# A change to a kernel

A Trainium2 kernel in raw Bass. Each change is traced through the code before it is run; then its result is given, and at the end why.

## The inputs

From the reference program:

~~~python
D_MODEL = 2048
BATCH = 1
SEQ = 256
DEPTH = 2
CHUNK = 64
N_A = DEPTH // 2
N_B = DEPTH - N_A
POOL_WINDOWS = (2, 4, 8, 16)
N_POOL_GROUPS = len(POOL_WINDOWS)
POOL_GC = D_MODEL // N_POOL_GROUPS
HEAD_DIM = 64
N_HEADS = D_MODEL // HEAD_DIM
KV_HEADS = N_HEADS // 8
GROUP = N_HEADS // KV_HEADS
WINDOW = 128
WIN_CHUNKS = WINDOW // CHUNK
ROT_DIM = HEAD_DIM // 4
ROPE_THETA = 500000.0
D_FF = ((8 * D_MODEL // 3 + 255) // 256) * 256
EPS = 1e-5
NEG = -1e30
kernel_name = "yoco_pool_swa_sink_hybrid"
_drawn_inputs = setup_inputs
def setup_inputs(seed: int = 0) -> dict:
    key = jax.random.key(seed)
    ks = jax.random.split(key, 16)
    f32 = jnp.float32
    D, F = D_MODEL, D_FF
    nrm = lambda k, shape, fan: jax.random.normal(k, shape, f32) * (fan ** -0.5)
    gain = lambda k, shape: 1.0 + 0.02 * jax.random.normal(k, shape, f32)
    return {
        "x": jax.random.normal(ks[0], (BATCH, SEQ, D), f32),
        "pool_norm": gain(ks[1], (N_A, D)),
        "pool_w": nrm(ks[2], (N_A, N_POOL_GROUPS, POOL_GC, POOL_GC), POOL_GC),
        "pool_b": 0.02 * jax.random.normal(ks[3], (N_A, N_POOL_GROUPS, POOL_GC), f32),
        "pool_scale": 0.5 + 0.1 * jax.random.normal(ks[4], (N_A, D), f32),
        "kv_norm": gain(ks[5], (D,)),
        "w_kv": nrm(ks[6], (D, 2 * KV_HEADS * HEAD_DIM), D),
        "attn_norm": gain(ks[7], (N_B, D)),
        "w_q": nrm(ks[8], (N_B, D, N_HEADS * HEAD_DIM), D),
        "sinks": jax.random.normal(ks[9], (N_B, N_HEADS), f32),
        "w_o": nrm(ks[10], (N_B, N_HEADS * HEAD_DIM, D), N_HEADS * HEAD_DIM),
        "ffn_norm": gain(ks[11], (DEPTH, D)),
        "w_gate": nrm(ks[12], (DEPTH, D, F), D),
        "w_up": nrm(ks[13], (DEPTH, D, F), D),
        "w_down": nrm(ks[14], (DEPTH, F, D), F),
        "final_norm": gain(ks[15], (D,)),
    }
def setup_inputs(seed=0):
    import zlib
    import numpy as np
    out = dict(_drawn_inputs(seed))
    spreads = {}
    factors = {'pool_norm': 5.41,
     'pool_b': 4.382,
     'kv_norm': 8.0,
     'attn_norm': 8.0,
     'sinks': 8.0,
     'ffn_norm': 2.925,
     'final_norm': 2.751}
    for name, (base, spread) in spreads.items():
        noise = np.random.default_rng([zlib.crc32(name.encode()), seed]).standard_normal(out[name].shape)
        drawn = base * np.exp(spread * noise) if base else spread * noise
        out[name] = __import__('jax').numpy.asarray(drawn.astype(out[name].dtype))
    for name, factor in factors.items():
        out[name] = (out[name] * factor).astype(out[name].dtype)
    return out
~~~

## The kernel

This version passes the check below. Parts that the changes do not touch are left out, as marked.

~~~python
from contextlib import ExitStack
import numpy as np
import concourse.bass as bass
from concourse import mybir
F32 = mybir.dt.float32
F32R = mybir.dt.float32r
ALU = mybir.AluOpType
ACT = mybir.ActivationFunctionType
AX_X = mybir.AxisListType.X
P = 128
D = 2048
S = 256
F = 5632
C = 512
T = S // P
KD = D // P
# ... lines 17 to 20 left out
CHUNK = 64
NCH = S // CHUNK
DH = 64
GROUPS = 4
HPG = 8
PAIRS = HPG // 2
ROT = DH // 4
# ... lines 28 to 36 left out
    for k0, a, b in loads:
        out += [(k0, a, 0), (k0 + a, b, a * C)]
    return out
UNITS_D = units_of(LOADS_D)
UNITS_F = units_of(LOADS_F)
UD, UF = len(UNITS_D), len(UNITS_F)
LAP_POOL = 0
LAP_GU = [1, 44]
LAP_DOWN = [23, 66]
LAP_KV = 35
LAP_Q = 36
LAP_O = 40
JOB_GU = [4, 39]
JOB_DOWN = [26, 61]
JOB_KV = 30
# ... lines 52 to 63 stand in the diff
G_POOL, G_FFN0, G_FFN1, G_KV, G_ATTN = range(5)
def trunk(nc, x, pool_w, pool_rows, w_kv, w_q, w_o, w_gate, w_up, w_down, final_norm,
          gain_cols, sink_rows, bands, rope, out):
    def rows(w):
        return w.rearrange("(k p) n -> p k n", p=P)
# ... lines 69 to 75 left out
    with ExitStack() as ctx:
        top = [(nc.sbuf_base + 31) // 32 * 32]
        def at(name, shape, dt, offset):
            return nc.alloc_sbuf_tensor_at(name, shape, dt, offset=offset)
# ... lines 80 to 87 left out
        xT_hi, o_xhi = place("xT_hi", [P, KD, S], F32R)
        xT_lo, o_xlo = place("xT_lo", [P, KD, S], F32R)
# ... lines 90 to 95 left out
        ident, _ = place("ident", [P, P], F32)
# ... lines 97 to 108 left out
        esink, _ = place("esink", [P, 2, PAIRS], F32)
        rsum, _ = place("rsum", [P, 2, PAIRS], F32)
        den, _ = place("den", [P, 2, PAIRS], F32)
        rden, _ = place("rden", [P, 2, PAIRS], F32)
        pT_hi, pT_lo = hT_hi[:, 0:KD, :], hT_lo[:, 0:KD, :]
        oT_hi, oT_lo = hT_hi[:, 0:KD, :], hT_lo[:, 0:KD, :]
        free_hi, free_lo = o_hi + 4 * KD * S, o_lo + 4 * KD * S
        xb = at("xb", [P, T, D], F32, free_hi)
        scale_b = at("scale_b", [P, D], F32, free_hi + 4 * T * D)
        bias_b = at("bias_b", [P, D], F32, free_lo)
        band = at("band", [P, len(WINDOWS), BANDW + P], F32, free_lo + 4 * D)
        band_r = at("band_r", [P, len(WINDOWS), BANDW + P], F32, free_lo + 4 * (D + 1088))
        vecs = at("vecs", [NBLK, 2, C], F32, o_hi)
        bprod = at("bprod", [NBLK, C], F32, o_hi + 4 * 2 * C)
        vec_r = at("vec_r", [NBLK, 2, 2, C], F32R, o_hi + 4 * 4 * C)
        pick = at("pick", [NBLK, NBLK, P], F32, free_lo + 4 * (D + 2 * 1088 + T * C))
# ... lines 125 to 136 stand in the diff
        xsq0 = at("xsq0", [P, D], F32, o_xlo)
        xsq1 = at("xsq1", [P, D], F32, o_xhi)
        hsq = at("hsq", [P, T, C], F32, top_ysc)
        gfin = at("gfin", [P, D], F32, o_xlo)
        res = at("res", [P, T, D], F32, o_xhi)
        assert top[0] <= nc.sbuf_usable_end, top[0] - nc.sbuf_usable_end
        acc = ctx.enter_context(nc.psum_tensor("acc", [P, 8, C], F32))
        BIAS_BANK = (4, 5, 2, 3)
        TURN, WORK = 4, 6
        def sem(name):
            return ctx.enter_context(nc.semaphore(name))
# ... lines 148 to 151 left out
        job_out = sem("job_out")
        t_full = [sem(f"t_full{b}") for b in range(2)]
        t_hi = [sem(f"t_hi{b}") for b in range(2)]
        t_free = [sem(f"t_free{b}") for b in range(2)]
# ... lines 156 to 178 left out
        mix_hi = sem("mix_hi")
        mix_free = sem("mix_free")
        ysc_done = sem("ysc_done")
        rope_step = sem("rope_step")
        kv_ready = sem("kv_ready")
        q_ready = sem("q_ready")
        s_full = sem("s_full")
        stat = sem("stat")
        sinkd_ready = sem("sinkd_ready")
        p_exp = sem("p_exp")
        den_step = sem("den_step")
        p_norm = sem("p_norm")
        tile0_done = sem("tile0_done")
        last_step = sem("last_step")
        res_ready = sem("res_ready")
        res_ready1 = sem("res_ready1")
        out_done = sem("out_done")
        def pair_bank(pair, t):
            return acc[:, bass.ds(2 * pair + t, 1), :].rearrange("p a n -> p (a n)")
        block = ctx.enter_context(nc.Block())
        @block.sync
        def _(sp):
            for t in range(T):
                for half in range(2):
                    cols = slice(half * D // 2, (half + 1) * D // 2)
                    sp.dma_start(h[:, t, cols], x_v[:, t, cols]).then_inc(x_in[2 * t + half], 16)
            sp.dma_start(band[:, :, :], bands).then_inc(band_in, 16)
            sp.dma_start(gains[:, :, :], gain_cols).then_inc(gains_in, 16)
            def load(lap, i, w, k0, tiles, col):
# ... lines 208 to 211 left out
                sp.dma_start(raw[:, slot, 0:tiles * C].rearrange("p (k n) -> p k n", k=tiles),
                             w[:, k0:k0 + tiles, bass.ds(col, C)]).then_inc(raw_in[slot], 16)
# ... lines 214 to 234 left out
            for n in range(0, 16, 2):
                job, i = O_FIRST[n]
# ... lines 237 to 251 left out
        def _(ac):
            def round_hi(lap, i, tiles, off, gain=None, k0=0):
                if i % 2 == 0:
                    ac.wait_ge(raw_in[(i // 2) % RING], 16 * (lap + i // 8 + 1))
                used = 8 * lap + i - RING + 1
                if not isinstance(used, int) or used > 0:
                    ac.wait_ge(unit_used, used)
                slot = raw[:, (i // 2) % RING, off:off + tiles * C]
                if gain is None:
                    nc.scalar.activation(w_hi[:, i % RING, 0:tiles * C], slot, ACT.Copy).then_inc(hi_ready, 1)
                    return
                for kk in range(tiles):
                    last = nc.scalar.activation(w_hi[:, i % RING, kk * C:(kk + 1) * C],
                                                slot[:, kk * C:(kk + 1) * C], ACT.Copy,
                                                scale=gains[:, gain, k0 + kk:k0 + kk + 1])
                last.then_inc(hi_ready, 1)
            def turn_hi(fill, dst, k, gain=None):
                for b in range(2):
                    ac.wait_ge(t_full[b], fill + 1)
# ... lines 271 to 274 left out
                    else:
                        for a in range(2):
                            kk = k + 2 * b + a
# ... lines 278 to 280 left out
            def mix_hi_part(g):
                for b in range(2):
                    ac.wait_ge(mix_full, 2 * g + b + 1)
                    for a in range(2):
                        kk = 4 * g + 2 * b + a
# ... lines 286 to 288 left out
            def squares(job, c, blk):
                ac.wait_ge(job_out, job + 1)
                for t in range(T):
                    if not isinstance(blk, int) or blk + t > 0:
                        ac.wait_ge(sq_done, 2 * blk + t)
                    else:
                        ac.wait_ge(warm, 1)
                    nc.scalar.activation(sqdump[:, :], hblk[:, t, :], ACT.Square,
                                         accum_out=sumsq[:, t, bass.ds(c, 1)]).then_inc(sq_done, 1)
            def root(n, t=None):
                cols = slice(0, T) if t is None else slice(t, t + 1)
                ac.wait_ge(total_ready, n + 1)
                nc.scalar.activation(rms[:, cols], total[:, cols], ACT.Sqrt, bias=eps[:, :],
                                     scale=1.0 / D).then_inc(rms_ready, 1)
            def gate_out(l, j):
                job = JOB_GU[l] + 2 * j
                ac.wait_ge(unit_used, 8 * (LAP_GU[l] + 2 * j) + UD)
                if isinstance(j, int):
                    ac.wait_ge(r_ready, 2 + 2 * l)
                    ac.wait_ge(h_stored, [4, 12][l])
                for t in range(T):
                    last = nc.scalar.activation(act[:, t, :], acc[:, 2 * (JOB_GU[l] % 2) + t, :], ACT.Silu,
                                                scale=r[:, t:t + 1])
                last.then_inc(job_out, 1)
            nc.scalar.dma_start(vecs[:, :, :], pool_rows).then_inc(scale_in, 16)
            ac.wait_ge(consts_ready, 1)
            nc.scalar.activation(sqdump[:, 0:1], eps[:, :], ACT.Sqrt).then_inc(warm, 1)
            ac.wait_ge(ident_ready, 2)
            nc.scalar.activation(pick_r[:, :, :], pick[:, :, :], ACT.Copy).then_inc(pick_ready, 1)
            ac.wait_ge(scale_in, 16)
            nc.scalar.activation(vec_r[:, 0, 0, :], vecs[:, 0, :], ACT.Copy).then_inc(vec_hi, 1)
            ac.wait_ge(bprod_ready, 1)
            nc.scalar.activation(vec_r[:, 1, 0, :], bprod[:, :], ACT.Copy).then_inc(vec_hi, 1)
            for t in range(T):
                ac.wait_ge(x_in[2 * t], 16)
# ... lines 324 to 326 left out
            for c in range(NBLK):
                ac.wait_ge(spread, c + 1)
                nc.scalar.activation(scale_b[:, c * C:(c + 1) * C], acc[:, c, :], ACT.Copy).then_inc(scale_ready, 1)
            def bias_out(c):
                ac.wait_ge(spread, NBLK + c + 1)
                nc.scalar.activation(bias_b[:, c * C:(c + 1) * C], acc[:, BIAS_BANK[c], :],
                                     ACT.Copy).then_inc(bias_ready, 1)
            ac.wait_ge(gains_in, 16)
# ... lines 335 to 346 left out
            def gate_up(l, j, first):
                lap = LAP_GU[l] + 2 * j
# ... lines 349 to 368 left out
            def down(l, b, first):
                lap = LAP_DOWN[l] + 3 * b
                for i, (k0, tiles, off) in enumerate(UNITS_F):
# ... lines 372 to 376 left out
                    if not first and i == 5:
                        if l == 0:
                            turn_hi(FILL_DOWN + b - 1, xT_hi, 4 * b - 4)
                        squares(JOB_DOWN[l] + b - 1, b - 1, BLK_DOWN[l] + b - 1)
            gate_up(0, 0, True)
            with ac.Fori(1, NFB) as j:
                gate_up(0, j, False)
            down(0, 0, True)
            with ac.Fori(1, NBLK) as b:
                down(0, b, False)
            def exps(item):
                g, n = item // NCH, item % NCH
                keys = CHUNK if n == 0 else 2 * CHUNK
                e = n % 2
# ... lines 391 to 397 stand in the diff
                                                acc[:, WORK + e, j * P:j * P + keys], ACT.Exp,
                                                bias=nmax[:, e, j:j + 1], scale=SCALE,
                                                accum_out=rsum[:, e, j:j + 1])
                last.then_inc(p_exp, 1)
            def q_out(job, dst):
                pair = job % 2
                for t in range(T):
# ... lines 405 to 433 stand in the diff
                    exps(NCH * g + 1)
                if s == 6:
                    prob_turn(g, 0)
                    exps(NCH * g + 2)
                if s == 7:
                    o_hi_part(g, 0)
                    exps(NCH * g + 3)
# ... lines 441 to 444 left out
            for i, (k0, tiles, off) in enumerate(UNITS_D):
                round_hi(LAP_KV, i, tiles, off, G_KV, k0)
                if i == 5:
                    turn_hi(FILL_DOWN + 3, xT_hi, 12)
# ... lines 449 to 451 left out
            for g in range(GROUPS):
                for i, (k0, tiles, off) in enumerate(UNITS_D):
                    round_hi(LAP_Q + g, i, tiles, off, G_ATTN, k0)
                    if i == 2:
                        ac.wait_ge(unit_used, 8 * (LAP_Q + g))
                        if g == 0:
                            ac.wait_ge(r_ready, 3)
                            for half, t in ((0, 1), (1, 0)):
# ... lines 460 to 473 stand in the diff
                        attention_step(g - 2, i + 5)
                    if g >= 1 and i >= 5:
                        attention_step(g - 1, i - 3)
            for n, (job, i) in enumerate(O_FIRST):
                k0, tiles, off = UNITS_D[i]
# ... lines 479 to 485 stand in the diff
                if n >= 5:
                    attention_step(3, n - 3)
            for b in range(2, NBLK):
                for i, (k0, tiles, off) in enumerate(UNITS_D):
                    round_hi(LAP_O + b, i, tiles, off)
                    c = {(2, 3): 0, (2, 6): 1, (3, 5): 2}.get((b, i))
                    if c is not None:
                        turn_hi(FILL_O + c, xT_hi, 4 * c, G_FFN1)
                        squares(JOB_O + c, c, BLK_O + c)
            gate_up(1, 0, True)
            with ac.Fori(1, NFB) as j:
                gate_up(1, j, False)
            ac.wait_ge(sq_done, 2 * BLK_DOWN[1])
            nc.scalar.activation(sqdump[:, 0:1], eps[:, :], ACT.Sqrt).then_inc(warm, 1)
            ac.wait_ge(warm, 2)
# ... lines 501 to 503 left out
            ac.wait_ge(h_stored, 4 * NBLK - 1)
            for t in range(T):
                root(4 + t, t)
                ac.wait_ge(r_ready, 5 + t)
                nc.scalar.activation(res[:, t, 0:2 * C], h[:, t, 0:2 * C], ACT.Copy,
                                     scale=r[:, t:t + 1]).then_inc(res_ready, 1)
        @block.vector
        def _(ve):
            def split_lo(lap, i, tiles, off, gain=None, k0=0):
                ve.wait_ge(hi_ready, 8 * lap + i + 1)
# ... lines 514 to 529 left out
            def turn_lo(fill_hi, dst, hi, k, gain=None):
                for b in range(2):
# ... lines 532 to 540 left out
                    last.then_inc(t_free[b], 1)
# ... lines 542 to 547 left out
            def pool_out(g):
# ... lines 549 to 559 left out
                last.then_inc(job_out, 1)
            def hblk_free(blk, fill):
                if fill is not None:
                    ve.wait_ge(t_full[1], fill + 1)
                ve.wait_ge(sq_done, 2 * blk)
                ve.wait_ge(h_stored, blk)
            def residual_out(pair, c, used, blk, fill):
# ... lines 567 to 571 left out
                last.then_inc(job_out, 1)
# ... lines 573 to 578 left out
            def up_out(l, j):
                job = JOB_GU[l] + 2 * j + 1
                pair = (JOB_GU[l] + 1) % 2
                ve.wait_ge(unit_used, 8 * (LAP_GU[l] + 2 * j) + 2 * UD)
                ve.wait_ge(job_out, job)
# ... lines 584 to 587 left out
                last.then_inc(job_out, 1)
# ... lines 589 to 624 left out
            def gate_up(l, j, first):
                lap = LAP_GU[l] + 2 * j
# ... lines 627 to 650 left out
            def down(l, b, first):
                lap = LAP_DOWN[l] + 3 * b
                for i, (k0, tiles, off) in enumerate(UNITS_F):
# ... lines 654 to 658 left out
                    if not first and i == 2:
                        pair = (JOB_DOWN[l] + b - 1) % 2
# ... lines 661 to 670 left out
            def row_stats(item):
                g, n = item // NCH, item % NCH
                keys = CHUNK if n == 0 else 2 * CHUNK
                e = n % 2
                heads = slice(PAIRS * g, PAIRS * (g + 1))
                ve.wait_ge(s_full, item + 1)
                nc.vector.reduce_max(mx[:, e, :], acc[:, WORK + e, :].rearrange("p (a k) -> p a k", a=PAIRS)[:, :, 0:keys],
                                     AX_X).then_inc(stat, 1)
                ve.wait_ge(stat, 2 * item + 1)
                nc.vector.scalar_tensor_tensor(out=nmax[:, e, :], in0=mx[:, e, :], scalar=-SCALE,
                                               in1=nsink[:, heads], op0=ALU.mult, op1=ALU.min).then_inc(stat, 1)
                ve.wait_ge(stat, 2 * item + 2)
                nc.vector.tensor_tensor(sinkd[:, e, :], sink[:, heads], nmax[:, e, :],
                                        ALU.add).then_inc(sinkd_ready, 1)
            def normalise(item):
                n = item % NCH
                keys = CHUNK if n == 0 else 2 * CHUNK
                e = n % 2
                ve.wait_ge(p_exp, item + 1)
                nc.vector.tensor_tensor(den[:, e, :], rsum[:, e, :], esink[:, e, :], ALU.add).then_inc(den_step, 1)
                ve.wait_ge(den_step, 2 * item + 1)
                nc.vector.reciprocal(rden[:, e, :], den[:, e, :]).then_inc(den_step, 1)
                ve.wait_ge(den_step, 2 * item + 2)
# ... lines 694 to 706 stand in the diff
                for e in range(2):
                    n = 2 * half + e
                    ve.wait_ge(t_hi[e], HI_G + 2 * g + half + 1)
                    cols = slice(n * CHUNK, (n + 1) * CHUNK)
                    nc.vector.tensor_tensor(oT_lo[:, PAIRS * g:PAIRS * (g + 1), cols],
                                            acc[:, TURN + e, 0:PAIRS * CHUNK].rearrange("p (a s) -> p a s", a=PAIRS),
# ... lines 713 to 734 stand in the diff
                    prob_turn(g, 1)
                if s == 9:
                    o_lo_part(g, 1)
            for i, (k0, tiles, off) in enumerate(UNITS_D):
                split_lo(LAP_KV, i, tiles, off, G_KV, k0)
                if i == 2:
                    residual_out((JOB_DOWN[0] + 3) % 2, 3, 8 * LAP_KV, BLK_DOWN[0] + 3, FILL_DOWN + 2)
                if i == 5:
                    turn_lo(HI_DOWN + 3, xT_lo, xT_hi, 12)
                if i == 6:
                    sum_up(BLK_DOWN[0] + 3)
            for g in range(GROUPS):
                for i, (k0, tiles, off) in enumerate(UNITS_D):
                    split_lo(LAP_Q + g, i, tiles, off, G_ATTN, k0)
                    if g == 0 and i == 0:
# ... lines 750 to 756 stand in the diff
                        attention_step(g - 2, i + 5)
                    if g >= 1 and i >= 5:
                        attention_step(g - 1, i - 3)
            for n, (job, i) in enumerate(O_FIRST):
                k0, tiles, off = UNITS_D[i]
                split_lo(LAP_O, n, tiles, (n % 2) * 2 * C)
# ... lines 763 to 766 left out
            for b in range(2, NBLK):
                for i, (k0, tiles, off) in enumerate(UNITS_D):
                    split_lo(LAP_O + b, i, tiles, off)
                    c = {(2, 3): 0, (2, 6): 1, (3, 5): 2}.get((b, i))
                    if c is not None:
# ... lines 772 to 785 left out
            for t in range(T):
# ... lines 787 to 801 left out
                ve.wait_ge(r_ready, 5 + t)
                ve.wait_ge(last_step, 3 * t + 3)
                nc.vector.tensor_scalar(res[:, t, 3 * C:], hblk[:, t, :], r[:, t:t + 1], None, ALU.mult)
                nc.vector.tensor_scalar(res[:, t, 2 * C:3 * C], h[:, t, 2 * C:3 * C], r[:, t:t + 1], None,
                                        ALU.mult).then_inc(res_ready1, 1)
        @block.tensor
        def _(te):
            def product(lap, i, at_hi, at_lo, k0, tiles, pair, first, last_unit, tokens=range(T)):
                te.wait_ge(unit_ready, 8 * lap + i + 1)
                w = i % RING
                for kk in range(tiles):
                    k = k0 + kk
                    cols = slice(kk * C, (kk + 1) * C)
                    for t in tokens:
                        tok = slice(t * P, (t + 1) * P)
                        dst = pair_bank(pair, t)
                        end = last_unit and kk == tiles - 1
                        nc.tensor.matmul(dst, at_hi[:, k, tok], w_hi[:, w, cols], start=first and kk == 0, stop=False)
                        nc.tensor.matmul(dst, at_hi[:, k, tok], w_lo[:, w, cols], start=False, stop=False)
                        last = nc.tensor.matmul(dst, at_lo[:, k, tok], w_hi[:, w, cols], start=False, stop=end)
                if T - 1 in tokens:
                    last.then_inc(unit_used, 1)
                return last
            def pair_free(job):
                if not isinstance(job, int) or job >= 2:
                    te.wait_ge(job_out, job - 1)
            def turn(src, fill):
                for b in range(2):
                    if not isinstance(fill, int) or fill > 0:
                        te.wait_ge(t_free[b], fill)
                    for a in range(2):
                        for t in range(T):
                            last = nc.tensor.transpose(acc[:, TURN + b, a * S + t * P:a * S + (t + 1) * P],
                                                       src[:, t, (2 * b + a) * P:(2 * b + a + 1) * P], ident[:, :])
                    last.then_inc(t_full[b], 1)
# ... lines 837 to 875 left out
            te.wait_ge(job_out, 1)
# ... lines 877 to 879 left out
            te.wait_ge(job_out, 2)
            turn(hblk, FILL_POOL + 1)
            pool_job(3)
            te.wait_ge(job_out, 3)
            turn(hblk, FILL_POOL + 2)
            def gate_up(l, j, first):
                lap = LAP_GU[l] + 2 * j
                for m in range(2):
                    job = JOB_GU[l] + 2 * j + m
                    pair_free(job)
                    for u, (k0, tiles, _) in enumerate(UNITS_D):
                        if first and m == 0 and u % 2 == 0:
                            te.wait_ge(t_free[1], [FILL_POOL, FILL_O][l] + u // 2 + 1)
                        product(lap, UD * m + u, xT_hi, xT_lo, k0, tiles, (JOB_GU[l] + m) % 2, u == 0, u == UD - 1)
                        if m == 0 and u == 2:
                            te.wait_ge(job_out, JOB_GU[l] + 2 * j)
# ... lines 896 to 899 left out
            def down(l, b, first):
                job = JOB_DOWN[l] + b
                pair_free(job)
                if first:
                    te.wait_ge(t_free[1], FILL_ACT[l] + NFB - 1)
                for u, (k0, tiles, _) in enumerate(UNITS_F):
                    if first and k0 + tiles > KF - 4:
                        te.wait_ge(t_free[1], FILL_ACT[l] + NFB)
                    product(LAP_DOWN[l] + 3 * b, u, hT_hi, hT_lo, k0, tiles, job % 2, u == 0, u == UF - 1)
                    if u == 2 and first:
                        te.wait_ge(job_out, job)
                        turn(act, FILL_ACT[l] + NFB - 1)
                    if u == 2 and not first and l == 0:
                        te.wait_ge(job_out, job)
# ... lines 914 to 920 left out
            pair_free(JOB_KV)
            for u, (k0, tiles, _) in enumerate(UNITS_D):
                if u % 2 == 0:
                    te.wait_ge(t_free[1], FILL_DOWN + u // 2 + 1)
                product(LAP_KV, u, xT_hi, xT_lo, k0, tiles, JOB_KV % 2, u == 0, u == UD - 1)
                if u == 2:
# ... lines 927 to 956 stand in the diff
                    last.then_inc(t_full[e], 1)
            def values(g, half):
# ... lines 959 to 971 stand in the diff
                if s == 2:
                    te.wait_ge(q_ready, g + 1)
                    q_turn(g, 0)
                if s == 3:
# ... lines 976 to 988 stand in the diff
                if s == 8:
                    prob_turn(g, 1)
                if s == 9:
                    values(g, 1)
            for g in range(GROUPS):
                pair_free(JOB_Q + g)
                for u, (k0, tiles, _) in enumerate(UNITS_D):
                    product(LAP_Q + g, u, xT_hi, xT_lo, k0, tiles, (JOB_Q + g) % 2, u == 0, u == UD - 1)
                    if g == 0 and u == 3:
                        te.wait_ge(kv_ready, 1)
# ... lines 999 to 1006 stand in the diff
                    if g >= 1 and u >= 2:
                        attention_step(g - 1, u)
            for n, (job, u) in enumerate(O_FIRST):
# ... lines 1010 to 1020 stand in the diff
                    attention_step(2, n + 8)
                elif n < 10:
                    attention_step(3, n)
            for b in range(2, NBLK):
                pair_free(JOB_O + b)
                for u, (k0, tiles, _) in enumerate(UNITS_D):
                    product(LAP_O + b, u, oT_hi, oT_lo, k0, tiles, (JOB_O + b) % 2, u == 0, u == UD - 1)
                    c = {(2, 0): 0, (2, 3): 1, (3, 2): 2}.get((b, u))
                    if c is not None:
                        te.wait_ge(job_out, JOB_O + c + 1)
                        turn(hblk, FILL_O + c)
# ... lines 1032 to 1047 left out
        def _(gp):
# ... lines 1049 to 1053 left out
            nc.gpsimd.memset(ident[:, :], 0.0).then_inc(ident_ready, 1)
# ... lines 1055 to 1059 left out
            for c in range(NBLK):
                cols = slice(c * C, (c + 1) * C)
# ... lines 1062 to 1067 left out
            def store(job, c):
                gp.wait_ge(job_out, job + 1)
# ... lines 1070 to 1075 left out
            def rotate(z, heads, n):
                half = ROT // 2
                for t in range(T):
                    zt = z[:, t, 0:heads * DH].rearrange("p (h d) -> p h d", h=heads)
                    cos = ropes[:, 0, t, :].unsqueeze(1).to_broadcast([P, heads, ROT])
                    sin = ropes[:, 1, t, :].unsqueeze(1).to_broadcast([P, heads, ROT])
                    a, b = rope_a[:, t, 0:heads, :], rope_b[:, t, 0:heads, :]
                    nc.gpsimd.tensor_tensor(a, zt[:, :, 0:ROT], cos, ALU.mult)
                    nc.gpsimd.tensor_tensor(b[:, :, 0:half], zt[:, :, half:ROT], sin[:, :, 0:half], ALU.mult)
                    last = nc.gpsimd.tensor_tensor(b[:, :, half:], zt[:, :, 0:half], sin[:, :, half:], ALU.mult)
                last.then_inc(rope_step, 1)
                gp.wait_ge(rope_step, n + 1)
                for t in range(T):
                    zt = z[:, t, 0:heads * DH].rearrange("p (h d) -> p h d", h=heads)
                    last = nc.gpsimd.tensor_tensor(zt[:, :, 0:ROT], rope_a[:, t, 0:heads, :],
# ... lines 1091 to 1097 stand in the diff
            with gp.Fori(0, NBLK) as b:
                store(JOB_O + b, b)
            gp.wait_ge(gfin_in, 16)
            with gp.Fori(0, NBLK - 1) as b:
                gp.wait_ge(job_out, JOB_DOWN[1] + b + 1)
                nc.gpsimd.tensor_tensor(h[:, :, bass.ds(b * C, C)], hblk[:, :, :],
                                        gfin[:, bass.ds(b * C, C)].unsqueeze(1).to_broadcast([P, T, C]),
                                        ALU.mult).then_inc(h_stored, 1)
def band_matrices():
    m = np.zeros((P, len(WINDOWS), BANDW + P), np.float32)
    for g, w in enumerate(WINDOWS):
        for t in range(P):
            for s in range(t, t + w):
                m[t, g, s] = np.float32(1) / np.float32(min(s + 1, w))
                if s < P:
                    m[t, g, BANDW + s] = np.float32(1) / np.float32(w)
            m[t, g, t] -= np.float32(1)
            m[t, g, BANDW + t] -= np.float32(1)
    return m
def rope_tables():
    half = ROT // 2
    inv = np.float32(THETA) ** (-np.arange(half, dtype=np.float32) * np.float32(2.0) / np.float32(ROT))
    ang = (np.arange(S, dtype=np.float32)[:, None] * inv.astype(np.float32)[None, :]).astype(np.float32)
    cos, sin = np.cos(ang.astype(np.float64)), np.sin(ang.astype(np.float64))
    both = np.stack([np.concatenate([cos, cos], 1), np.concatenate([-sin, sin], 1)]).astype(np.float32)
    return np.ascontiguousarray(both.reshape(2, T, P, ROT).transpose(2, 0, 1, 3))
def kernel(x, pool_norm, pool_w, pool_b, pool_scale, kv_norm, w_kv, attn_norm, w_q, sinks, w_o,
           ffn_norm, w_gate, w_up, w_down, final_norm):
# ... lines 1126 to 1132 stand in the diff
        "w_kv": w_kv, "w_q": w_q, "w_o": w_o, "w_gate": w_gate, "w_up": w_up, "w_down": w_down,
        "final_norm": np.asarray(final_norm).reshape(1, D),
        "gain_cols": np.stack([np.asarray(g).reshape(KD, P).T for g in gains], axis=1),
        "sink_rows": np.repeat(by_head, CHUNK, axis=0),
        "bands": band_matrices(), "rope": rope_tables(),
    }
    arrays = {n + "_in": np.ascontiguousarray(a) for n, a in arrays.items()}
# ... lines 1140 to 1146 left out
~~~

## The check

Each version is built for the chip and then run in the instruction-level simulator with its race detector on. The run must end, and the outputs must be finite and agree with the reference within bounds. A version can fail by a data race, a semaphore race, a deadlock, NaN or inf, wrong values, a read of memory that it has not written, or a refusal by the build. The simulator fills memory that was never written with NaN and refuses most reads of bytes that still belong to an earlier tile.

## Change 1, to the kernel above

~~~diff
--- before.py
+++ after.py
@@ -52,12 +52,13 @@
 JOB_Q = 31
 JOB_O = 35
 FILL_POOL, HI_POOL = 0, 0
-FILL_ACT, HI_ACT = [4, 48], [4, 31]
+FILL_ACT, HI_ACT = [4, 44], [4, 31]
 FILL_DOWN, HI_DOWN = 15, 15
 FILL_K = 19
 FILL_G = 20
 HI_G = 19
-FILL_O, HI_O = 44, 27
+FILL_Q = 5
+FILL_O, HI_O = FILL_G + GROUPS * FILL_Q, 27
 BLK_DOWN = [4, 12]
 BLK_O = 8
 O_FIRST = [(0, i) for i in range(6)] + [(1, i) for i in range(6)] + [(0, 6), (0, 7), (1, 6), (1, 7)]
@@ -125,12 +126,13 @@
         pick_r = at("pick_r", [NBLK, NBLK, P], F32R, free_lo + 4 * (D + 2 * 1088 + T * C + NBLK * P))
         top_ysc = free_lo + 4 * (D + 2 * 1088)
         ysc = at("ysc", [P, T, C], F32, free_lo + 4 * (D + 2 * 1088))
-        kv = at("kv", [P, T, C], F32, free_hi)
+        kk = at("kk", [P, T, C], F32, free_hi)
+        vv = at("vv", [P, T, GROUPS * DH], F32, free_hi + 4 * 5120)
         q = at("q", [P, T, C], F32, free_hi + 4 * 1024)
         rope_a = at("rope_a", [P, T, HPG, ROT], F32, free_hi + 4 * 2048)
         rope_b = at("rope_b", [P, T, HPG, ROT], F32, free_hi + 4 * 2304)
-        kT = at("kT", [DH, GROUPS, 3, 2 * CHUNK], F32, free_hi + 4 * 2560)
-        qT = at("qT", [DH, NCH, HPG, CHUNK], F32, free_hi + 4 * 4096)
+        kT = at("kT", [2 * DH, GROUPS, 3, 2 * CHUNK], F32, free_hi + 4 * 2560)
+        qT = at("qT", [2 * DH, NCH, PAIRS, CHUNK], F32, free_hi + 4 * 4096)
         prob = at("prob", [P, 2, PAIRS, 2 * CHUNK], F32, free_lo)
         probT = at("probT", [P, 2, PAIRS, P], F32, free_lo + 4 * 1024)
         v_mid = at("v_mid", [P, GROUPS * DH], F32, free_lo + 4 * 2048)
@@ -391,7 +393,7 @@
                 ac.wait_ge(sinkd_ready, item + 1)
                 if item >= 2:
                     before, half = (item - 2) // NCH, ((item - 2) % NCH) // 2
-                    ac.wait_ge(t_full[e], FILL_G + 6 * before + 2 + 2 * half + 1)
+                    ac.wait_ge(t_full[e], FILL_G + FILL_Q * before + 1 + 2 * half + 1)
                 nc.scalar.activation(esink[:, e, :], sinkd[:, e, :], ACT.Exp)
                 for j in range(PAIRS):
                     last = nc.scalar.activation(prob[:, e, j, 0:keys],
@@ -405,29 +407,37 @@
                     last = nc.scalar.activation(dst[:, t, :], acc[:, 2 * pair + t, :], ACT.Copy,
                                                 scale=r[:, t:t + 1])
                 last.then_inc(job_out, 1)
-            def q_turn(g, t):
-                ac.wait_ge(t_full[0], FILL_G + 6 * g + t + 1)
+            def kv_out(job):
+                pair = job % 2
+                for t in range(T):
+                    k_heads = acc[:, 2 * pair + t, 0:GROUPS * DH].rearrange("p (g d) -> p g d", g=GROUPS)
+                    nc.scalar.activation(kk[:, t, :].rearrange("p (g a d) -> p g a d", g=GROUPS, a=2),
+                                         k_heads.unsqueeze(2).to_broadcast([P, GROUPS, 2, DH]), ACT.Copy,
+                                         scale=r[:, t:t + 1])
+                    last = nc.scalar.activation(vv[:, t, :], acc[:, 2 * pair + t, GROUPS * DH:], ACT.Copy,
+                                                scale=r[:, t:t + 1])
+                last.then_inc(job_out, 1)
+            def q_turn(g):
+                ac.wait_ge(t_full[0], FILL_G + FILL_Q * g + 1)
                 nc.scalar.activation(
-                    qT[:, 2 * t:2 * t + 2, 0:4, :].rearrange("d n h s -> d h n s"),
-                    acc[0:DH, TURN, :].rearrange("d (h n s) -> d h n s", h=4, n=2),
+                    qT[:, 0:2, :, :].rearrange("d n i s -> d i n s"),
+                    acc[:, TURN, :].rearrange("d (i n s) -> d i n s", i=PAIRS, n=2),
                     ACT.Copy).then_inc(t_free[0], 1)
             def prob_turn(g, half):
                 keys = CHUNK if half == 0 else P
-                ac.wait_ge(t_full[0], FILL_G + 6 * g + 2 + 2 * half + 1)
+                ac.wait_ge(t_full[0], FILL_G + FILL_Q * g + 1 + 2 * half + 1)
                 nc.scalar.activation(probT[0:keys, 0, :, :].rearrange("k a s -> k (a s)"),
                                      acc[0:keys, TURN, :], ACT.Copy).then_inc(t_free[0], 1)
             def o_hi_part(g, half):
                 for e in range(2):
                     n = 2 * half + e
-                    ac.wait_ge(t_full[e], FILL_G + 6 * g + 3 + 2 * half + 1)
+                    ac.wait_ge(t_full[e], FILL_G + FILL_Q * g + 2 + 2 * half + 1)
                     nc.scalar.activation(oT_hi[:, PAIRS * g:PAIRS * (g + 1), n * CHUNK:(n + 1) * CHUNK],
                                          acc[:, TURN + e, 0:PAIRS * CHUNK].rearrange("p (a s) -> p a s", a=PAIRS),
                                          ACT.Copy).then_inc(t_hi[e], 1)
             def attention_step(g, s):
                 if s == 2:
-                    q_turn(g, 0)
-                if s == 3:
-                    q_turn(g, 1)
+                    q_turn(g)
                 if s == 4:
                     exps(NCH * g)
                 if s == 5:
@@ -460,14 +470,14 @@
                                 tok = slice(half * CHUNK, (half + 1) * CHUNK)
                                 nc.scalar.activation(v_mid[tok, :], acc[tok, 2 * (JOB_KV % 2) + t, GROUPS * DH:],
                                                      ACT.Copy, scale=r[tok, t:t + 1])
-                            q_out(JOB_KV, kv)
+                            kv_out(JOB_KV)
                         else:
                             if g >= 2:
-                                ac.wait_ge(t_full[1], FILL_G + 6 * (g - 2) + 2)
+                                ac.wait_ge(t_full[1], FILL_G + FILL_Q * (g - 2) + 1)
                             q_out(JOB_Q + g - 1, q)
                     if g == 0 and i == 6:
                         ac.wait_ge(t_full[0], FILL_K + 1)
-                        kT0 = acc[0:DH, TURN, :].rearrange("d (g s) -> d g s", g=GROUPS)
+                        kT0 = acc[:, TURN, :].rearrange("d (g s) -> d g s", g=GROUPS)
                         nc.scalar.activation(kT[:, :, 0, :], kT0, ACT.Copy)
                         nc.scalar.activation(kT[:, :, 1, CHUNK:], kT0[:, :, CHUNK:], ACT.Copy).then_inc(t_free[0], 1)
                     if g >= 2 and i < 5:
@@ -479,7 +489,7 @@
                 round_hi(LAP_O, n, tiles, (n % 2) * 2 * C)
                 if n == 2:
                     ac.wait_ge(unit_used, 8 * LAP_O)
-                    ac.wait_ge(t_full[1], FILL_G + 6 * 2 + 2)
+                    ac.wait_ge(t_full[1], FILL_G + FILL_Q * 2 + 1)
                     q_out(JOB_Q + 3, q)
                 if n < 5:
                     attention_step(2, n + 5)
@@ -694,13 +704,13 @@
                 nc.vector.tensor_tensor(prob[:, e, :, 0:keys], prob[:, e, :, 0:keys],
                                         rden[:, e, :].unsqueeze(2).to_broadcast([P, PAIRS, keys]),
                                         ALU.mult).then_inc(p_norm, 1)
-            def q_turn(g, t):
-                ve.wait_ge(t_full[1], FILL_G + 6 * g + t + 1)
+            def q_turn(g):
+                ve.wait_ge(t_full[1], FILL_G + FILL_Q * g + 1)
                 nc.vector.tensor_copy(
-                    qT[:, 2 * t:2 * t + 2, 4:8, :].rearrange("d n h s -> d h n s"),
-                    acc[0:DH, TURN + 1, :].rearrange("d (h n s) -> d h n s", h=4, n=2)).then_inc(t_free[1], 1)
+                    qT[:, 2:4, :, :].rearrange("d n i s -> d i n s"),
+                    acc[:, TURN + 1, :].rearrange("d (i n s) -> d i n s", i=PAIRS, n=2)).then_inc(t_free[1], 1)
             def prob_turn(g, half):
-                ve.wait_ge(t_full[1], FILL_G + 6 * g + 2 + 2 * half + 1)
+                ve.wait_ge(t_full[1], FILL_G + FILL_Q * g + 1 + 2 * half + 1)
                 nc.vector.tensor_copy(probT[:, 1, :, :].rearrange("k a s -> k (a s)"),
                                       acc[:, TURN + 1, :]).then_inc(t_free[1], 1)
             def o_lo_part(g, half):
@@ -713,22 +723,20 @@
                                             oT_hi[:, PAIRS * g:PAIRS * (g + 1), cols].bitcast(F32),
                                             ALU.subtract).then_inc(t_free[e], 1)
             def attention_step(g, s):
-                if s == 2:
-                    q_turn(g, 0)
                 if s == 3:
-                    q_turn(g, 1)
+                    q_turn(g)
                 if s == 4:
                     row_stats(NCH * g)
                     row_stats(NCH * g + 1)
                 if s == 5:
                     normalise(NCH * g)
-                    row_stats(NCH * g + 2)
                     normalise(NCH * g + 1)
                 if s == 6:
+                    row_stats(NCH * g + 2)
+                    row_stats(NCH * g + 3)
                     prob_turn(g, 0)
-                    row_stats(NCH * g + 3)
+                if s == 7:
                     normalise(NCH * g + 2)
-                if s == 7:
                     o_lo_part(g, 0)
                     normalise(NCH * g + 3)
                 if s == 8:
@@ -750,7 +758,7 @@
                         invert(2)
                     if g == 0 and i == 6:
                         ve.wait_ge(t_full[1], FILL_K + 1)
-                        kT1 = acc[0:DH, TURN + 1, :].rearrange("d (g s) -> d g s", g=GROUPS)
+                        kT1 = acc[:, TURN + 1, :].rearrange("d (g s) -> d g s", g=GROUPS)
                         nc.vector.tensor_copy(kT[:, :, 2, :], kT1)
                         nc.vector.tensor_copy(kT[:, :, 1, 0:CHUNK], kT1[:, :, 0:CHUNK]).then_inc(t_free[1], 1)
                     if g >= 2 and i < 5:
@@ -927,30 +935,34 @@
                     te.wait_ge(job_out, JOB_KV)
                     turn(hblk, FILL_DOWN + 3)
             def q_turn(g, t):
-                for b in range(2):
-                    te.wait_ge(t_free[b], FILL_G + 6 * g + t)
-                    for a in range(4):
-                        head = 4 * b + a
-                        last = nc.tensor.transpose(acc[0:DH, TURN + b, a * P:(a + 1) * P],
-                                                   q[:, t, head * DH:(head + 1) * DH], ident[:, :])
-                    last.then_inc(t_full[b], 1)
-            def scores(g, n):
-                item, e = NCH * g + n, n % 2
-                keys = CHUNK if n == 0 else 2 * CHUNK
-                window = max(n - 1, 0)
+                te.wait_ge(t_free[t], FILL_G + FILL_Q * g)
+                for i in range(PAIRS):
+                    last = nc.tensor.transpose(acc[:, TURN + t, i * P:(i + 1) * P],
+                                               q[:, t, i * P:(i + 1) * P], ident[:, :])
+                last.then_inc(t_full[t], 1)
+            def scores(g, half):
+                item = NCH * g + 2 * half
                 if item >= 2:
-                    te.wait_ge(p_exp, item - 1)
-                for j in range(PAIRS):
-                    last = nc.tensor.matmul(acc[:, WORK + e, j * P:j * P + keys],
-                                            qT[:, n, 2 * j:2 * j + 2, :].rearrange("d h s -> d (h s)"),
-                                            kT[:, g, window, 0:keys], start=True, stop=True)
-                last.then_inc(s_full, 1)
+                    te.wait_ge(p_exp, item)
+                for swap in range(2):
+                    for a in range(2):
+                        for e in range(2):
+                            n = 2 * half + e
+                            keys = CHUNK if n == 0 else 2 * CHUNK
+                            window = max(n - 1, 0)
+                            par = e ^ swap
+                            side = slice(par * DH, (par + 1) * DH)
+                            col = (2 * par + a) * P
+                            last = nc.tensor.matmul(acc[:, WORK + e, col:col + keys],
+                                                    qT[side, n, 2 * a:2 * a + 2, :].rearrange("d i s -> d (i s)"),
+                                                    kT[side, g, window, 0:keys], start=True, stop=True)
+                last.then_inc(s_full, 2)
             def prob_turn(g, half):
                 for e in range(2):
                     n = 2 * half + e
                     keys = CHUNK if n == 0 else 2 * CHUNK
                     te.wait_ge(p_norm, NCH * g + n + 1)
-                    te.wait_ge(t_free[e], FILL_G + 6 * g + 2 + 2 * half)
+                    te.wait_ge(t_free[e], FILL_G + FILL_Q * g + 1 + 2 * half)
                     for j in range(PAIRS):
                         last = nc.tensor.transpose(acc[0:keys, TURN + e, j * P:(j + 1) * P],
                                                    prob[:, e, j, 0:keys], ident[:, :])
@@ -959,13 +971,12 @@
                 for e in range(2):
                     n = 2 * half + e
                     keys = CHUNK if n == 0 else 2 * CHUNK
-                    te.wait_ge(t_free[e], FILL_G + 6 * g + 3 + 2 * half)
+                    te.wait_ge(t_free[e], FILL_G + FILL_Q * g + 2 + 2 * half)
                     cols = slice(g * DH, (g + 1) * DH)
-                    vcols = slice((GROUPS + g) * DH, (GROUPS + g + 1) * DH)
-                    v = [kv[0:CHUNK, 0, vcols], kv[:, 0, vcols], v_mid[:, cols], kv[:, 1, vcols]][n]
-                    for hh in range(2):
-                        last = nc.tensor.matmul(acc[hh * DH:(hh + 1) * DH, TURN + e, 0:PAIRS * CHUNK], v,
-                                                probT[0:keys, e, :, hh * CHUNK:(hh + 1) * CHUNK],
+                    v = [vv[0:CHUNK, 0, cols], vv[:, 0, cols], v_mid[:, cols], vv[:, 1, cols]][n]
+                    for rg in range(2):
+                        last = nc.tensor.matmul(acc[rg * DH:(rg + 1) * DH, TURN + e, 0:PAIRS * CHUNK], v,
+                                                probT[0:keys, e, 2 * rg:2 * rg + 2, :].rearrange("k a s -> k (a s)"),
                                                 start=True, stop=True)
                     last.then_inc(t_full[e], 1)
             def attention_step(g, s):
@@ -976,13 +987,10 @@
                     q_turn(g, 1)
                 if s == 4:
                     for b in range(2):
-                        te.wait_ge(t_free[b], FILL_G + 6 * g + 2)
+                        te.wait_ge(t_free[b], FILL_G + FILL_Q * g + 1)
                     scores(g, 0)
+                if s == 6:
                     scores(g, 1)
-                if s == 5:
-                    scores(g, 2)
-                if s == 6:
-                    scores(g, 3)
                     prob_turn(g, 0)
                 if s == 7:
                     values(g, 0)
@@ -999,8 +1007,8 @@
                         for t in range(T):
                             te.wait_ge(t_free[t], FILL_K)
                             for a in range(GROUPS):
-                                last = nc.tensor.transpose(acc[0:DH, TURN + t, a * P:(a + 1) * P],
-                                                           kv[:, t, a * DH:(a + 1) * DH], ident[:, :])
+                                last = nc.tensor.transpose(acc[:, TURN + t, a * P:(a + 1) * P],
+                                                           kk[:, t, a * P:(a + 1) * P], ident[:, :])
                             last.then_inc(t_full[t], 1)
                     if g >= 2 and u < 2:
                         attention_step(g - 2, u + 8)
@@ -1010,11 +1018,11 @@
                 if u == 0:
                     pair_free(JOB_O + job)
                 if n == 0:
-                    te.wait_ge(t_free[1], FILL_G + 6 * 1 + 6)
+                    te.wait_ge(t_free[1], FILL_G + FILL_Q * 2)
                 if u == 4 and job == 0:
-                    te.wait_ge(t_free[1], FILL_G + 6 * 2 + 6)
+                    te.wait_ge(t_free[1], FILL_G + FILL_Q * 3)
                 if n == 12:
-                    te.wait_ge(t_free[1], FILL_G + 6 * 3 + 6)
+                    te.wait_ge(t_free[1], FILL_G + FILL_Q * 4)
                 k0, tiles, _ = UNITS_D[u]
                 product(LAP_O, n, oT_hi, oT_lo, k0, tiles, (JOB_O + job) % 2, u == 0, u == UD - 1)
                 if n < 2:
@@ -1091,7 +1099,7 @@
                                                    rope_b[:, t, 0:heads, :], ALU.add)
                 return last
             gp.wait_ge(job_out, JOB_KV + 1)
-            rotate(kv, GROUPS, 0).then_inc(kv_ready, 1)
+            rotate(kk, HPG, 0).then_inc(kv_ready, 1)
             for g in range(GROUPS):
                 gp.wait_ge(job_out, JOB_Q + g + 1)
                 rotate(q, HPG, g + 1).then_inc(q_ready, 1)
@@ -1126,7 +1134,7 @@
     import concourse.bacc as bacc
     from concourse.bass_utils import run_bass_kernel_spmd
     gains = [pool_norm[0], ffn_norm[0], ffn_norm[1], kv_norm, attn_norm[0]]
-    by_head = np.asarray(sinks).reshape(GROUPS * PAIRS, 2).T
+    by_head = np.asarray(sinks).reshape(GROUPS, 2, 2, 2).transpose(2, 0, 3, 1).reshape(2, GROUPS * PAIRS)
     arrays = {
         "x": x, "pool_w": pool_w,
         "pool_rows": np.stack([np.asarray(v).reshape(NBLK, C) for v in (pool_scale, pool_b)], axis=1),
~~~

### Trace

1. Hunks in order.
- Constants: `FILL_Q = 5`, `FILL_O` computed, `FILL_ACT[1]` becomes 44.
- Buffers: `kv` becomes `kk` and `vv`; `kT` and `qT` take 128 partitions, and `qT` has PAIRS instead of HPG.
- ScalarE: new fill counts, `kv_out`, `q_turn(g)` once, and kT0 on 128 partitions.
- VectorE: one `q_turn` at s==3, moved `row_stats`, and kT1 on 128 partitions.
- TensorE: q_turn per bank, `scores(g, half)` in banks 6 and 7 with `s_full` +2, values by j halves, steps 5 and 6 reordered, transposes of `kk`, and new waits before the O product.
- GpSimd: `rotate(kk, HPG, 0)`.
- Host: a new order for the sinks.

2. Space, in floats from free_hi.
- kk is 0..1024, q 1024..2048, rope_a up to 2304 and rope_b up to 2560.
- kT is 4·3·128 = 1536, giving 2560..4096. qT is 4·4·64 = 1024, giving 4096..5120. vv is 2·256 = 512, giving 5120..5632.
- Nothing overlaps. The old qT ran to 6144, so the reach shrinks.
- The bytes of vv belonged to hT_hi, last read by the down job. `ac.wait_ge(unit_used, 8 * (LAP_Q + g))` with LAP_Q 36 stands before `kv_out`, after every down product and the whole KV lap.

3. The name `kk` is also a loop variable. In `round_hi` and `product` it is local to those functions, so `kv_out`, the transposes and `rotate(kk, ...)` see the tensor. Some block-level lines are left out; the printed ones do not rebind it there.

4. `kv_out`: output [P,4,2,64], input with g step 64, a step 0, d step 1. That is three free dims, read from PSUM by ScalarE, which is legal. One `job_out` increment, as before. v_mid is read from acc before it. GpSimd waits `job_out` JOB_KV+1, rotates 8 heads (rope_a holds 8), then `kv_ready`; TensorE reads kk after that. vv lies on the same chain, since its writes precede the increment on ScalarE.

5. K transposes: `kk[:, t, a*P:(a+1)*P]` holds group a twice, so partitions 0..63 and 64..127 both receive K of group a. kT windows 0, 1 and 2 are filled as before, window 1 as chunk 2 then chunk 1, which matches v_mid's ((0,1),(1,0)).

6. Fill counts, per bank and group: q_turn 1, prob 2, values 3, prob 4, values 5.
- prob half 0 waits `t_free` 5g+1 and is read at 5g+2; values half 0 waits 5g+2 and is read at 5g+3.
- Half 1 gives waits 5g+3 and 5g+4, reads 5g+4 and 5g+5.
- With g=0 the first is 20, after the K fill at 19. With g=3 the last is 40, equal to FILL_O = 20+20. Four O fills give 44 = FILL_ACT[1].
- HI counts keep 2 per group: 19+8 = 27.
- The O waits are 30, 35 and 40, the ends of groups 1, 2 and 3.

7. Is q overwritten too early? `t_full[1]` at FILL_G+5(g-2)+1 comes from q_turn(g-2,1), which follows q_turn(g-2,0) on TensorE, whose matmuls complete in program order (the Trainium skill, TensorE page). Both reads are over. For qT, TensorE's scores(g-1,1) in step 6 precede q_turn(g,0) and q_turn(g,1), and the writers wait for these fills.

8. Head mapping. After q_turn, row par·64+d, pair i holds head 2i+par.
- Scores take i = 2a+r as rows r·64+s, and column block j = 2·par+a. The head is 4a+2r+par.
- Sinks reshaped (g,a,r,par) and transposed (2,0,3,1) give (r,g,par,a), so column 4g+2par+a on rows r. They agree.
- values: rows par·64+d take j = 2par and 2par+1, columns (a, r, s), so block 2a+r = i. oT rows get head 2i+par as w_o expects.

9. Scores synchronisation. Half 0 of g=0 has item 0 and no wait. Half 1 waits `p_exp` 2; g=1 half 0 waits 4. All exps of both banks are done, and row_stats reads precede them through `sinkd_ready`. `s_full` goes 0, 2, 4; VectorE waits 1, 2, 3, 4. The wait for 1 is met by the jump to 2, from one source only. The Trainium skill lists compute increments as 1; it states no refusal of 2, so a small doubt stays.

10. Deadlock by steps. TensorE s=4 needs ScalarE s2 and VectorE s3. TensorE s=6 needs `p_exp` 4g+2 (ScalarE s4, s5), then `p_norm` 4g+1 and 4g+2 (VectorE s5). VectorE s=6 needs `s_full` 4g+4 from TensorE s6 scores, issued before its prob_turn. ScalarE s6 exps(4g+2) needs sinkd from VectorE s6. VectorE s7 normalise(4g+2) needs that; o_lo_part needs ScalarE s7 o_hi_part, then exps(4g+3) serves normalise(4g+3). Each need points to an equal or earlier step in consistent order. No cycle; the RING value is in unseen lines, but the step placement does not move.

11. Small buffers. row_stats(4g+2) rewrites nmax[0] after normalise(4g), which waited for exps(4g); row_stats(4g+3) likewise follows normalise(4g+1). exps(4g+2) rewrites esink[0] and prob[0] only after `t_full[0]` of prob_turn half 0, which waited `p_norm`. The `stat` and `den_step` items still ascend.

12. Row tiles in scores: par 0 uses rows 0..63 and par 1 rows 64..127. The PSUM page forbids two row tiles writing one bank at the same time. Order as (row, bank): (0,6)(64,7)(0,6)(64,7)(64,6)(0,7)(64,6)(0,7).
- Neighbours always differ in bank. At the swap, (64,6) comes after (64,7) on the same rows, so it streams after it; the earlier (0,6) completes before that one, by the program-order completion rule.
- (0,7) starts behind (64,6), which starts behind (64,7). So matmuls of the two row tiles in one bank never stream side by side.
- No semaphore stands there, so a detector that demands one would report bank 6 or 7. This is the residual risk.

13. Operand legality: scores operands both start at partition 0 or 64 with K=64, output M=128 from partition 0. values output starts at 0 or 64 with M=64 and 256 columns. Each group is one `start=True` matmul with nothing accumulated across.

14. Weighing: counts, layouts, lifetimes and step order all close. The riskiest new access is the row-64 matmul into bank WORK+e without a semaphore, closed by `par = e ^ swap` and in-order completion. Next is `then_inc(s_full, 2)`. The forecast is a pass; a bank conflict is the likeliest alternative.

Verdict before the run: it passes the check (chance of passing: 75 in 100).

### Result

The version failed with a data race.

~~~text
PsumBankConflict: PSUM bank conflict (core 0): PE WRITE(acc) and the earlier PE WRITE(acc) both use PSUM bank 6, partitions 0-31, and nothing orders them: the earlier instruction is PE instruction #3735 and engine PE is only synchronized with PE instructions through #3720. PSUM collision: two Tensor Engine matmuls from different row tiles (stationary operands at SBUF partitions 0 and 64, tiling mode 64x128) write the same PSUM bank quadrant (partitions 0-127 and 0-127) without ordering. The PE array runs different row tiles of one tiling mode concurrently; on trn2 this is NRT error 1004 (PSUM_COLLISION) at 4 or more fp32 columns per matmul and silently wrong sums at 1-2 columns.
Prior Instruction I-5083 :  PE Matmult out=[dt.float32@acc_set+3200:[[4096, 128], [1, 64]]] in=[dt.float32@kT_93_set:[[1536, 64], [1, 64]], dt.float32@qT_94_set+128:[[1024, 64], [1, 128]]] start_tensor_calc=True stop_tensor_calc=True tile_size=(64, 128) tile_position=(0, 0) 
Current Instruction I-5085 :  PE Matmult out=[dt.float32@acc_set+3328:[[4096, 128], [1, 64]]] in=[dt.float32@kT_93_set+98304:[[1536, 64], [1, 64]], dt.float32@qT_94_set+65536:[[1024, 64], [1, 128]]] start_tensor_calc=True stop_tensor_calc=True tile_size=(64, 128) tile_position=(64, 0) 
~~~

## Trying a fix

Step 12 named this risk. Prior I-5083 (`swap` 0, `a` 1) writes bank 6 from row tile 0; current I-5085 (`swap` 1, `a` 0) writes it from tile 64. PE is synchronized only through #3720, short of #3735. `scores` must wait on a completion between swaps; `s_full` can carry it.

~~~diff
--- before.py
+++ after.py
@@ -684,5 +684,5 @@
                 e = n % 2
                 heads = slice(PAIRS * g, PAIRS * (g + 1))
-                ve.wait_ge(s_full, item + 1)
+                ve.wait_ge(s_full, item - e + 2)
                 nc.vector.reduce_max(mx[:, e, :], acc[:, WORK + e, :].rearrange("p (a k) -> p a k", a=PAIRS)[:, :, 0:keys],
                                      AX_X).then_inc(stat, 1)
@@ -946,4 +946,6 @@
                     te.wait_ge(p_exp, item)
                 for swap in range(2):
+                    if swap == 1:
+                        te.wait_ge(s_full, item + 1)
                     for a in range(2):
                         for e in range(2):
@@ -957,5 +959,5 @@
                                                     qT[side, n, 2 * a:2 * a + 2, :].rearrange("d i s -> d (i s)"),
                                                     kT[side, g, window, 0:keys], start=True, stop=True)
-                last.then_inc(s_full, 2)
+                    last.then_inc(s_full, 1)
             def prob_turn(g, half):
                 for e in range(2):
~~~

Each bank has one row tile per swap, and the wait for item + 1 orders the swaps. The next call is ordered by `p_exp`. `s_full` still gains 2 per call; `row_stats` now waits 2, 2, 4, 4, so it cannot read a half-filled bank. TensorE waits only on its own issued matmuls, so no cycle is added. The new attention layout has not yet run to the end, so a later fault or wrong values remain possible. Chance of passing: 86 in 100.

The patched version passed the check.

The run confirms that the wait on `s_full` between the swaps satisfies the race detector, and that outputs, waits and build hold; the patched version was not run on a chip. It cures the fault: swap 1 starts only after swap 0 has completed. Overlap across the swaps is given up, while both row tiles still work within a swap. The increment of 2 is split, so `item - e + 2` is needed in `row_stats`. The printed code shows no other place to mend.

## Why change 1 failed

The deciding rule is in the message and in the Trainium skill's PSUM page: different row tiles may not access one bank at the same time, and software must synchronise them. Before the change every score matmul read from partition 0, so one row tile wrote both banks and queue order was enough.

Such overlap harms a chip (error 1004, per the PSUM page). Whether this pair would overlap on a chip, with one rows-64 matmul between, was not run.

The trace in hindsight. Step 12 went wrong. It listed the exact pair, then closed it with "matmuls of the two row tiles in one bank never stream side by side". That rested on (64,6) queuing behind (64,7) and on completion in program order.

In-order completion says which matmul ends first, not that (0,6) has ended before (64,6) starts writing. The Trainium skill's TensorE page lets row tiles run concurrently, starting about 4 ns apart, and lets one matmul's drain overlap the next one's fill. In the failing version `scores` had only `p_exp` before both rounds and `s_full` after them, so no semaphore wait ordered the rounds. Step 12 noted that a detector might object, yet step 14 called the access closed.

The doubt in step 9 over `then_inc(s_full, 2)` is not what the message reports. The patched version increments by 1 twice, so its pass does not settle that doubt.

To carry over. When a change splits matmuls over row tiles (operands that start at different partitions, here 0 and 64), list row tile and PSUM bank quadrant for each, and require a semaphore wait or an explicit drain between writes to one bank quadrant from different row tiles of one tiling mode. Queue order or an intervening matmul does not count, even for disjoint columns.
